# A change to a kernel

A Trainium2 kernel in Tile for eight cores. Each change is traced through the code before it is run; then its result is given, and at the end why.

## The reference

~~~python
import jax, jax.numpy as jnp
from jax import lax
import numpy as np
D_MODEL = 1024
BATCH = 1
SEQ = 2048
DEPTH = 1
CHUNK = 64
MEM_LEN = 256
D_CONV = 3 * D_MODEL // 8
CONV_K = 31
D_POOL = 3 * D_MODEL // 8
POOL_WINDOWS = (2, 4, 8, 16)
N_POOL_GROUPS = len(POOL_WINDOWS)
POOL_GROUP = D_POOL // N_POOL_GROUPS
D_MEM = D_MODEL - D_CONV - D_POOL
N_MEM_HEADS = 4
MEM_HEAD_DIM = D_MEM // N_MEM_HEADS
D_MIX = D_CONV + D_POOL + D_MEM
D_IN = 2 * D_CONV + D_POOL + D_MEM
D_FF = 11 * D_MODEL // 4
FFN_K = 3
LN_EPS = 1e-5
DEEPNORM_ALPHA = (2.0 * DEPTH) ** 0.25
DEEPNORM_BETA = (8.0 * DEPTH) ** -0.25
kernel_name = "hybrid_conv_pool_memxattn_deepnorm_encoder"
def layer_norm(x, g, b):
    xf = x.astype(jnp.float32)
    mu = jnp.mean(xf, axis=-1, keepdims=True)
    var = jnp.mean(jnp.square(xf - mu), axis=-1, keepdims=True)
    return ((xf - mu) * lax.rsqrt(var + LN_EPS) * g.astype(jnp.float32) + b.astype(jnp.float32)).astype(x.dtype)
def causal_depthwise_conv(u, w, b):
    k, c = w.shape
    y = lax.conv_general_dilated(
        u, w[:, None, :].astype(u.dtype), window_strides=(1,), padding=[(k - 1, 0)],
        dimension_numbers=("NWC", "WIO", "NWC"), feature_group_count=c)
    return y + b.astype(u.dtype)
def pool_mixer(u, w_pool, scale):
    s = u.shape[1]
    uf = u.astype(jnp.float32)
    c = jnp.cumsum(uf, axis=1)
    maxw = max(POOL_WINDOWS)
    cp = jnp.pad(c, ((0, 0), (maxw, 0), (0, 0)))
    t1 = jnp.arange(1, s + 1, dtype=jnp.float32)[:, None]
    outs = []
    for g, w in enumerate(POOL_WINDOWS):
        lo, hi = g * POOL_GROUP, (g + 1) * POOL_GROUP
        win_sum = c[:, :, lo:hi] - cp[:, maxw - w:maxw - w + s, lo:hi]
        outs.append(win_sum / jnp.minimum(t1, float(w)) - uf[:, :, lo:hi])
    d = jnp.stack(outs, axis=2).astype(u.dtype)
    y = jnp.einsum("bsgc,gcd->bsgd", d, w_pool).reshape(u.shape)
    return y * scale
def memory_cross_attention(q, mem, w_mk, w_mv):
    b, s, _ = q.shape
    m = mem.shape[1]
    qh = q.reshape(b, s, N_MEM_HEADS, MEM_HEAD_DIM)
    kh = (mem @ w_mk).reshape(b, m, N_MEM_HEADS, MEM_HEAD_DIM)
    vh = (mem @ w_mv).reshape(b, m, N_MEM_HEADS, MEM_HEAD_DIM)
    scores = jnp.einsum("bshd,bmhd->bhsm", qh, kh).astype(jnp.float32) * (MEM_HEAD_DIM ** -0.5)
    probs = jax.nn.softmax(scores, axis=-1).astype(vh.dtype)
    o = jnp.einsum("bhsm,bmhd->bshd", probs, vh)
    return o.reshape(b, s, D_MEM)
def mixer(x, mem, w_in, conv_w, conv_b, conv_ln_g, conv_ln_b, pool_w, pool_scale, w_mk, w_mv, w_out):
    h = x @ w_in
    a_val = h[..., :D_CONV]
    a_gate = h[..., D_CONV:2 * D_CONV]
    p_in = h[..., 2 * D_CONV:2 * D_CONV + D_POOL]
    q = h[..., 2 * D_CONV + D_POOL:]
    a = a_val * jax.nn.sigmoid(a_gate)
    a = causal_depthwise_conv(a, conv_w, conv_b)
    a = jax.nn.silu(layer_norm(a, conv_ln_g, conv_ln_b))
    p = pool_mixer(p_in, pool_w, pool_scale)
    mo = memory_cross_attention(q, mem, w_mk, w_mv)
    return jnp.concatenate([a, p, mo], axis=-1) @ w_out
def conv_ffn(x, w_up, ffn_conv_w, ffn_conv_b, w_down):
    u = causal_depthwise_conv(x @ w_up, ffn_conv_w, ffn_conv_b)
    g = u[..., :D_FF]
    v = u[..., D_FF:]
    return (jax.nn.silu(g) * v) @ w_down
def setup_float32(seed: int = 0) -> dict:
    key = jax.random.key(0)
    ks = jax.random.split(key, 24)
    f32 = jnp.float32
    nrm = lambda k, shape, s: jax.random.normal(k, shape, f32) * s
    L = DEPTH
    return {
        "x": nrm(ks[0], (BATCH, SEQ, D_MODEL), 1.0),
        "mem": nrm(ks[1], (BATCH, MEM_LEN, D_MODEL), 1.0),
        "ln0_g": 1.0 + nrm(ks[2], (D_MODEL,), 0.02),
        "ln0_b": nrm(ks[3], (D_MODEL,), 0.02),
        "w_in": nrm(ks[4], (L, D_MODEL, D_IN), D_MODEL ** -0.5),
        "conv_w": nrm(ks[5], (L, CONV_K, D_CONV), CONV_K ** -0.5),
        "conv_b": nrm(ks[6], (L, D_CONV), 0.02),
        "conv_ln_g": 1.0 + nrm(ks[7], (L, D_CONV), 0.02),
        "conv_ln_b": nrm(ks[8], (L, D_CONV), 0.02),
        "pool_w": nrm(ks[9], (L, N_POOL_GROUPS, POOL_GROUP, POOL_GROUP), POOL_GROUP ** -0.5),
        "pool_scale": 1.0 + nrm(ks[10], (L, D_POOL), 0.1),
        "w_mk": nrm(ks[11], (L, D_MODEL, D_MEM), D_MODEL ** -0.5),
        "w_mv": nrm(ks[12], (L, D_MODEL, D_MEM), D_MODEL ** -0.5 * DEEPNORM_BETA),
        "w_out": nrm(ks[13], (L, D_MIX, D_MODEL), D_MIX ** -0.5 * DEEPNORM_BETA),
        "ln1_g": 1.0 + nrm(ks[14], (L, D_MODEL), 0.02),
        "ln1_b": nrm(ks[15], (L, D_MODEL), 0.02),
        "w_up": nrm(ks[16], (L, D_MODEL, 2 * D_FF), D_MODEL ** -0.5),
        "ffn_conv_w": nrm(ks[17], (L, FFN_K, 2 * D_FF), FFN_K ** -0.5),
        "ffn_conv_b": nrm(ks[18], (L, 2 * D_FF), 0.02),
        "w_down": nrm(ks[19], (L, D_FF, D_MODEL), D_FF ** -0.5 * DEEPNORM_BETA),
        "ln2_g": 1.0 + nrm(ks[20], (L, D_MODEL), 0.02),
        "ln2_b": nrm(ks[21], (L, D_MODEL), 0.02),
    }
def reference_float32(x, mem, ln0_g, ln0_b, w_in, conv_w, conv_b, conv_ln_g, conv_ln_b, pool_w, pool_scale,
              w_mk, w_mv, w_out, ln1_g, ln1_b, w_up, ffn_conv_w, ffn_conv_b, w_down, ln2_g, ln2_b):
    x = layer_norm(x, ln0_g, ln0_b)
    for l in range(DEPTH):
        y = mixer(x, mem, w_in[l], conv_w[l], conv_b[l], conv_ln_g[l], conv_ln_b[l],
                  pool_w[l], pool_scale[l], w_mk[l], w_mv[l], w_out[l])
        x = layer_norm(DEEPNORM_ALPHA * x + y, ln1_g[l], ln1_b[l])
        y = conv_ffn(x, w_up[l], ffn_conv_w[l], ffn_conv_b[l], w_down[l])
        x = layer_norm(DEEPNORM_ALPHA * x + y, ln2_g[l], ln2_b[l])
    return x
_drawn_inputs = setup_float32
def setup_float32(seed=0):
    import zlib
    import numpy as np
    out = dict(_drawn_inputs(seed))
    spreads = {}
    factors = {'mem': 3.846,
     'ln0_g': 2.669,
     'ln0_b': 2.992,
     'conv_b': 7.414,
     'conv_ln_g': 40.429,
     'conv_ln_b': 44.094,
     'w_mk': 4.455,
     'w_mv': 3.731,
     'ln1_g': 2.757,
     'ln1_b': 2.748,
     'ffn_conv_b': 6.926,
     'ln2_g': 8.744,
     'ln2_b': 8.128}
    for name, (base, spread) in spreads.items():
        noise = np.random.default_rng([zlib.crc32(name.encode()), seed]).standard_normal(out[name].shape)
        drawn = base * np.exp(spread * noise) if base else spread * noise
        out[name] = __import__('jax').numpy.asarray(drawn.astype(out[name].dtype))
    for name, factor in factors.items():
        out[name] = (out[name] * factor).astype(out[name].dtype)
    return out
def setup_inputs():
    return {k: jnp.asarray(v).astype(jnp.bfloat16) for k, v in setup_float32(0).items()}
def reference(**inputs):
    out = reference_float32(**{k: v.astype(jnp.float32) for k, v in inputs.items()})
    return jax.tree.map(lambda v: v.astype(jnp.bfloat16), out)
~~~

## The kernel

This version passes the check below. Parts that the changes do not touch are left out, as marked.

~~~python
from contextlib import ExitStack
import ml_dtypes
import numpy as np
from concourse import bass, mybir
from concourse.libnrt import (
    PhysicalAddress,
    get_dma_mask_from_physical,
    logical_to_physical_core_id,
)
A = mybir.AluOpType
F = mybir.ActivationFunctionType
E = mybir.EngineType
BF = mybir.dt.bfloat16
F32 = mybir.dt.float32
AX = mybir.AxisListType
ALPHA = 2.0 ** 0.25
EPS = 1e-5
WINDOWS = (2, 4, 8, 16)
KC = 31
T = 256
HALO = 32
NW = T + HALO
MEM = 32
GROUPS = [list(range(8))]
def input_shard_spec():
# ... lines 26 to 45 stand in the diff
    return full, first, halo
def _peer(arm, rank):
    logical = arm.logical - arm.logical % 8 + rank
    return logical_to_physical_core_id(logical, arm.node_id_4, trn_type="TRN2")
def _mask(src, dst):
    return get_dma_mask_from_physical(src, dst)
def _send(tcc, arm, rank, dst, src, sem):
    me, to = int(arm) % 128, _peer(arm, rank)
    pa = PhysicalAddress.from_phys(to)
    tcc.remote_dma(
        dst,
        src,
        remote_sem=sem,
        pid=pa.pnc,
        routing_id=pa.rid,
        dma_engine_mask=_mask(me, to),
    )
def _arrivals(arm, ranks):
    me = int(arm) % 128
    return sum(bin(_mask(_peer(arm, r), me)).count("1") for r in ranks)
def kernel(tc, ins, outs):
    nc = tc.nc
# ... lines 68 to 75 stand in the diff
    pm = np.concatenate([np.tile(np.eye(128 // g), (g, g)) / g for g in (2, 4)], axis=1)
    t_pm = nc.inline_tensor(pm.astype(np.float32), name="t_pm")
    ctx = ExitStack()
    cp = ctx.enter_context(tc.sbuf_pool(name="const", bufs=1))
    ev = ctx.enter_context(tc.sbuf_pool(name="work", bufs=2))
    ps = ctx.enter_context(tc.psum_pool(name="ps", bufs=8))
    def ct(shape, dt, name):
        return cp.tile(shape, dt, name=name)
    early = ExitStack()
    ep = early.enter_context(tc.sbuf_pool(name="early", bufs=1))
    def et(shape, dt, name):
        return ep.tile(shape, dt, name=name)
    x = ins["x"][0]
    xt = [et([128, 1024], BF, f"xt{i}") for i in range(2)]
    ident = ct([128, 128], BF, "ident")
    mem = et([MEM, 1024], BF, "mem")
    wk = et([128, 8, 256], BF, "wk")
    wv = et([128, 8, 256], BF, "wv")
    w_in = et([128, 8, 1408], BF, "w_in")
    wi = ins["w_in"][0].rearrange("(k p) n -> p k n", p=128)
    vecA = et([16, 128], BF, "vecA")
    vecB = et([28, 128], BF, "vecB")
    cw = et([32, 384], BF, "cw")
    wT = et([128, 12, 8], BF, "wT")
# ... lines 100 to 109 stand in the diff
    def small(eng, dst, nm):
        src = ins[nm][:] if nm.startswith("ln0") else ins[nm][0]
        eng.dma_start(out=dst, in_=src.rearrange("(r f) -> r f", f=128))
    wiv = lambda a, b, lo, hi: nc.sync.dma_start(out=w_in[:, a:b, lo:hi], in_=wi[:, a:b, lo:hi])
    vrow = {"ln0_g": 0, "ln0_b": 8, "ln1_g": 0, "ln1_b": 8, "conv_b": 16, "conv_ln_g": 19, "conv_ln_b": 22, "pool_scale": 25}
    nc.vector.memset(wp[:], 0.0)
    nc.vector.memset(wT[:], 0.0)
# ... lines 117 to 146 stand in the diff
        nc.sync.dma_start(out=fvec[:, 0:3, :], in_=ins["ffn_conv_w"][0].rearrange("k (c f) -> c k f", f=128))
        nc.sync.dma_start(out=fvec[:, 3, :], in_=ins["ffn_conv_b"][0].rearrange("(c f) -> c f", f=128))
    def load_pool_w():
        pw = ins["pool_w"][0]
        for slot, g, lo, n, at in (
# ... lines 152 to 158 stand in the diff
    def load_up(b):
        t = ev.tile([128, 8, 2, 256], BF, name="wup", bufs=6)
        for h in range(2):
            nc.sync.dma_start(out=t[:, :, h, :], in_=wup_src[:, :, h, 256 * b : 256 * (b + 1)])
        wup.append(t)
    def load_down(a, b):
        nc.sync.dma_start(out=wd[:, a:b], in_=wd_src[:, a:b])
    def bank(shape=(128, 1024)):
        return ps.tile(list(shape), BF, name="pt", tag="b")
    def mmbank(shape=(128, 512)):
        return ps.tile(list(shape), F32, name="mm", tag="b")
    def finish_stats(mv, n, eps):
        nc.vector.tensor_scalar(out=mv[:n, 2:3], in0=mv[:n, 1:2], scalar1=eps, scalar2=None, op0=A.add)
        nc.gpsimd.tensor_tensor(out=mv[:n, 3:4], in0=mv[:n, 2:3], in1=half[:n], op=A.pow)
    def stats(chunks, n=128, eps=EPS):
        st = ev.tile([128, 2, 6], F32, name="st", bufs=4)
        mv = ev.tile([128, 6], F32, name="mv", bufs=4)
        for i, c in enumerate(chunks):
            nc.vector.bn_stats(out=st[:n, i], in_=c)
        nc.vector.bn_aggr(out=mv[:n, 0:2], in_=st[:n, 0 : len(chunks)])
        finish_stats(mv, n, eps)
        return mv[:n, 0:1], mv[:n, 3:4], mv
    def minus_mu_rs(mv, n=128):
        nc.vector.scalar_tensor_tensor(out=mv[:n, 4:5], in0=mv[:n, 0:1], scalar=-1.0, in1=mv[:n, 3:4], op0=A.mult, op1=A.mult)
        return mv[:n, 4:5]
    def normalize(dst, src, mu, rs):
        nc.vector.tensor_scalar(out=dst, in0=src, scalar1=mu, scalar2=rs, op0=A.subtract, op1=A.mult)
    def gb(nm, k):
        v = v_a if nm == "ln0" else v_t
        return (v[:, vrow[nm + "_g"] + k : vrow[nm + "_g"] + k + 1], v[:, vrow[nm + "_b"] + k : vrow[nm + "_b"] + k + 1])
    v_a = ct([128, 16], F32, "v_a")
    v_t = ct([128, 28], F32, "v_t")
    Wd = et([128, 96, 32], BF, "Wd")
# ... lines 192 to 227 stand in the diff
            nc.tensor.matmul(p_[32 * j : 32 * j + 32, 32 * g : 32 * g + KC], cw[0:KC, 32 * g : 32 * g + 32],
                             ident[0:KC, 0:KC], start=True, stop=True, tile_position=(0, 32 * j))
    for j in range(4):
        nc.scalar.activation(
            out=wT[32 * j : 32 * j + 32, :, j // 3 : 8],
            in_=p_[32 * j : 32 * j + 32, 0:384].rearrange("p (g k) -> p g k", k=32)[:, :, (2 - j) % 4 : 31 : 4],
            func=F.Copy, scale=0.5,
        )
    nc.gpsimd.tensor_tensor(
        out=Wd[:],
        in0=i4[:].unsqueeze(1).to_broadcast([128, 96, 32]),
# ... lines 239 to 279 stand in the diff
    for c in range(2):
        for k in range(8):
            nc.tensor.matmul(p_[:, MEM * c : MEM * c + MEM], wk[:, k, 128 * c : 128 * c + 128], memT[:, k, :],
                             start=(k == 0), stop=(k == 7))
    nc.vector.tensor_copy(out=kv[:, 0:64], in_=p_[:, 0:64])
    p_ = mmbank()
    for k in range(8):
        for j in range(4):
            h = 2 * (j % 2) + j // 2
# ... lines 289 to 310 stand in the diff
        for k in range(8):
# ... lines 312 to 333 stand in the diff
    mixT = et([128, 8, 256], BF, "mixT")
    dT = et([96, 4, 256], BF, "dT")
    yT = et([128, 3, 256], BF, "yT")
    sT = et([128, 3, 256], BF, "sT")
# ... lines 338 to 347 stand in the diff
        for c in range(2):
            for hh in range(2):
                nc.tensor.matmul(S[hh][:, 256 * c : 256 * c + 256],
                                 qT[64 * hh : 64 * hh + 64, c, 128 * t : 128 * t + 128],
                                 kv_all[64 * hh : 64 * hh + 64, :, MEM * c : MEM * c + MEM], start=True, stop=True)
        sm = ev.tile([128, 4, 4], F32, name="sm")
        for hh in range(2):
            nc.vector.tensor_reduce(out=sm[:, 0, 2 * hh : 2 * hh + 2], in_=S[hh][:].rearrange("p (c m) -> p c m", c=2),
# ... lines 356 to 379 stand in the diff
            hh, c = j // 2, j % 2
            nc.scalar.activation(out=P[t][:, j, :], in_=S[hh][:, 256 * c : 256 * c + 256], func=F.Exp,
                                 scale=0.125, bias=sm[:, 1, j : j + 1], accum_out=sm[:, 2, j : j + 1])
        nc.vector.reciprocal(out=sm[:, 3, :], in_=sm[:, 2, :])
        for j in range(4):
            nc.vector.tensor_scalar(out=Pn[t][:, :, j, :], in0=P[t][:, j, :].rearrange("p (r m) -> p r m", m=MEM),
                                    scalar1=sm[:, 3, j : j + 1], scalar2=1.0 / ALPHA, op0=A.mult, op1=A.mult)
    def attn_T(t):
        p_ = bank()
        for r in range(8):
            nc.tensor.transpose(p_[:, 128 * r : 128 * r + 128], Pn[t][:, r].rearrange("p j m -> p (j m)"), ident[:])
        dst, src = PT[:, :, 128 * t : 128 * t + 128], p_[:].rearrange("p (r t) -> p r t", r=8)
        if t:
            nc.vector.tensor_copy(out=dst, in_=src)
        else:
            nc.scalar.activation(out=dst, in_=src, func=F.Copy)
    softmax(0)
    for q in range(3):
        nc.vector.tensor_scalar(out=yT[:, q, :], in0=cbk[q][:, 0:256], scalar1=v_t[:, cb + q : cb + q + 1], scalar2=None, op0=A.add)
    softmax(1)
    for c, parts in enumerate((((0, 0), (1, 1)), ((2, 1), (3, 2)), ((4, 2), (5, 3)))):
        p_ = mmbank()
        for n, (slot, g) in enumerate(parts):
            nc.tensor.matmul(p_[:, 0:256], wp[:, slot, :], dT[:, g, :], start=(n == 0), stop=(n == 1))
        nc.scalar.activation(out=mixT[:, 3 + c, :], in_=p_[:, 0:256], func=F.Copy,
                             scale=v_t[:, vrow["pool_scale"] + c : vrow["pool_scale"] + c + 1])
    attn_T(0)
    nc.scalar.activation(out=dummy[:, 0:1], in_=sms[1][1][0:1, 2, 3:4], func=F.Silu)
    cl = []
    for t in range(2):
        p_ = bank()
        for q in range(3):
            nc.tensor.transpose(p_[:, 128 * q : 128 * q + 128], yT[:, q, 128 * t : 128 * t + 128], ident[:])
        cl.append((p_, stats([p_[:, 0:384]])))
    attn_T(1)
    yn = []
    for p_, (mu, rs, _) in cl:
        y_ = ev.tile([128, 384], BF, name="yn")
        normalize(y_[:], p_[:, 0:384], mu, rs)
        yn.append(y_)
    x1T = ct([128, 8, 256], BF, "x1T")
    xn1 = [ct([128, 1024], BF, f"xn1{i}") for i in range(2)]
    zb = {}
    def out_mm(t, n, ks, start, stop):
        if start:
            zb[t, n] = mmbank()
        p_ = zb[t, n]
        for j, k in enumerate(ks):
            nc.tensor.matmul(p_[:], mixT[:, k, 128 * t : 128 * t + 128], w_out[:, k, 512 * n : 512 * n + 512],
                             start=(start and j == 0), stop=(stop and k == ks[-1]))
            if start and j == 0:
                for i in range(4):
                    nc.tensor.matmul(p_[:, 128 * i : 128 * i + 128],
                                     x0T[:, 4 * n + i, 128 * t : 128 * t + 128], ident[:],
                                     start=False, stop=False, skip_group_check=True)
    for n in range(2):
        out_mm(0, n, (3, 4, 5), True, False)
    o_ = [mmbank() for _ in range(2)]
    for r in range(8):
        for j in range(4):
            hh, c = j // 2, j % 2
            nc.tensor.matmul(o_[c][64 * hh : 64 * hh + 64, 0:256], kv_all[32 * j : 32 * j + 32, r, 64:128],
                             PT[32 * j : 32 * j + 32, r, :], start=(r == 0), stop=(r == 7), tile_position=(32 * j, 64 * hh))
    for c in range(2):
        nc.vector.tensor_copy(out=mixT[:, 6 + c, :], in_=o_[c][:, 0:256])
    for t in range(2):
        p2 = bank()
        for q in range(3):
            nc.tensor.transpose(p2[:, 128 * q : 128 * q + 128], yn[t][:, 128 * q : 128 * q + 128], ident[:])
        for q in range(3):
            nc.scalar.activation(out=sT[:, q, 128 * t : 128 * t + 128], in_=p2[:, 128 * q : 128 * q + 128], func=F.Silu,
                                 scale=v_t[:, cg + q : cg + q + 1], bias=v_t[:, cbb + q : cbb + q + 1])
        nc.vector.tensor_scalar(out=mixT[:, 0:3, 128 * t : 128 * t + 128], in0=sT[:, :, 128 * t : 128 * t + 128],
                                scalar1=1.0 / ALPHA, scalar2=None, op0=A.mult)
    for n in range(2):
        out_mm(0, n, (6, 7), False, False)
    inner.close()
    for b in range(6):
        load_up(b)
    nc.sync.dma_start(out=pmat[:], in_=t_pm[:, :])
    rows = {}
    for nm in ("ln2_g", "ln2_b"):
        for G in (2, 4):
            w, n = 1024 // G, 128 // G
            rows[nm, G] = ct([128, w], BF, f"row_{nm}_{G}")
            for q in range(G):
                nc.sync.dma_start(out=rows[nm, G][n * q : n * q + n, :], in_=ins[nm][0][w * q : w * q + w].partition_broadcast(n))
    p_ = bank()
    for v in range(4):
        nc.tensor.transpose(p_[:, 44 * v : 44 * v + 44], fvec[:, v, :], ident[0:44, 0:44])
    nc.vector.tensor_copy(out=fv[:].rearrange("p v c -> p (v c)"), in_=p_[:, 0:176])
    nc.vector.tensor_scalar(out=fv[:, :, 22:44], in0=fv[:, :, 22:44], scalar1=1.0 / ALPHA, scalar2=None, op0=A.mult)
    EPS1 = EPS / ALPHA**2
    def ln1(t):
        z = [zb[t, n] for n in range(2)]
        mu, rs, mv = stats([z[0][:], z[1][:]], eps=EPS1)
        nmr = minus_mu_rs(mv)
        normalize(xn1[t][:, 0:512], z[0][:], mu, rs)
        nc.scalar.activation(out=xn1[t][:, 512:1024], in_=z[1][:], func=F.Identity, scale=rs, bias=nmr)
    def ln1_T(t):
        for n in range(2):
            p_ = bank()
            for i in range(4):
                k = 4 * n + i
                nc.tensor.transpose(p_[:, 128 * i : 128 * i + 128], xn1[t][:, 128 * k : 128 * k + 128], ident[:])
            for i in range(4):
                k = 4 * n + i
                g_, b_ = gb("ln1", k)
                dst, src = x1T[:, k, 128 * t : 128 * t + 128], p_[:, 128 * i : 128 * i + 128]
                if n == 0:
                    nc.vector.tensor_scalar(out=dst, in0=src, scalar1=g_, scalar2=b_, op0=A.mult, op1=A.add)
                else:
                    nc.scalar.activation(out=dst, in_=src, func=F.Identity, scale=g_, bias=b_)
# ... lines 493 to 503 left out
    lp = ctx.enter_context(tc.sbuf_pool(name="late", bufs=1, reuse_waits="tile"))
# ... lines 505 to 514 left out
    def up_mm(i, lo, hi):
        if i not in banks:
            banks[i] = mmbank()
        w = wup[i // 2]
        for h in range(2):
            for k in (0, 4, 1, 5, 2, 6, 3, 7):
                nc.tensor.matmul(banks[i][:, 256 * h + lo : 256 * h + hi],
                                 w[:, k, h, 128 * (i % 2) : 128 * (i % 2) + 128], x1T[:, k, lo:hi],
                                 start=(k == 0), stop=(k == 7))
    def up_post(i):
# ... lines 525 to 527 left out
        a = [ev.tile([128, 256], F32, name=f"acc{h}", bufs=3) for h in range(2)]
        a0 = ev.tile([128, 256], F32, name="acc2", bufs=3)
        r = [ev.tile([128, 256], BF, name=f"accb{h}", bufs=3) for h in range(2)]
        for h in range(2):
            c = 22 * h + i
            nc.scalar.activation(out=a[h][:], in_=u[:, h, :], func=F.Identity, scale=fv[:, 2, c : c + 1], bias=fv[:, 3, c : c + 1])
        c = 22 + i
        nc.scalar.activation(out=a0[:, 2:256], in_=u[:, 1, 0:254], func=F.Copy, scale=fv[:, 0, c : c + 1])
        for h in range(2):
            c = 22 * h + i
            nc.vector.scalar_tensor_tensor(out=a[h][:, 2:256], in0=u[:, h, 1:255], scalar=fv[:, 1, c : c + 1],
                                           in1=a[h][:, 2:256], op0=A.mult, op1=A.add)
        nc.vector.scalar_tensor_tensor(out=r[0][:, 2:256], in0=u[:, 0, 0:254], scalar=fv[:, 0, i : i + 1],
                                       in1=a[0][:, 2:256], op0=A.mult, op1=A.add)
        nc.gpsimd.tensor_tensor(out=r[1][:, 2:256], in0=a[1][:, 2:256], in1=a0[:, 2:256], op=A.add)
        sg = ev.tile([128, 256], BF, name="sg", bufs=3)
        nc.scalar.activation(out=sg[:, 2:256], in_=r[0][:, 2:256], func=F.Silu)
        nc.gpsimd.tensor_tensor(out=hT[:, i, 2:256], in0=sg[:, 2:256], in1=r[1][:, 2:256], op=A.mult)
# ... lines 546 to 564 left out
    with tc.collective(replica_groups=GROUPS, shared_outs=[uprev[:]], sems=1) as tcc:
        for arm in tc.SwitchCoreId([E.Pool]):
            r = arm.logical % 8
            if r < 7:
                _send(tcc, arm, r + 1, uprev[:], ulast[:], tcc.sems[0])
            else:
                tcc.wait_entry_barrier(synchronizes=[uprev[:]])
            if r > 0:
                tcc.wait_inc(tcc.sems[0], _arrivals(arm, [r - 1]), acquire=[uprev[:]])
# ... lines 574 to 582 left out
    nc.vector.tensor_tensor(out=fix[:], in0=V[:, :, 0:2], in1=fvb(0), op=A.mult)
    nc.vector.tensor_tensor(out=tmp[:], in0=V[:, :, 1:3], in1=fvb(1), op=A.mult)
    nc.vector.tensor_tensor(out=fix[:], in0=fix[:], in1=tmp[:], op=A.add)
    nc.vector.tensor_tensor(out=tmp[:], in0=V[:, :, 2:4], in1=fvb(2), op=A.mult)
    nc.vector.tensor_tensor(out=fix[:], in0=fix[:], in1=tmp[:], op=A.add)
    nc.vector.tensor_tensor(out=fix[:], in0=fix[:], in1=fvb(3), op=A.add)
    sgx = ct([128, 22, 2], F32, "sgx")
    nc.scalar.activation(out=sgx[:], in_=fix[:, 0:22, :], func=F.Silu)
    nc.vector.tensor_tensor(out=hT[:, :, 0:2], in0=sgx[:], in1=fix[:, 22:44, :], op=A.mult)
    PIECES = ((192, 2), (128, 2), (64, 2), (32, 4), (0, 4))
    every = [lp.tile([128, 8, 1024 // G], BF, name=f"every{i}") for i, (_, G) in enumerate(PIECES)]
    ov = out[0].rearrange("(r t) d -> t r d", r=8)
    pz = {}
    def down_stats(i):
        st = ev.tile([128, 6], F32, name="st2")
        mv = ev.tile([128, 2], F32, name="mv2")
        nc.vector.bn_stats(out=st[:], in_=pz[i][:, 0 : 1024 // PIECES[i][1]])
        nc.vector.bn_aggr(out=mv[:], in_=st[:])
        nc.vector.scalar_tensor_tensor(out=mv[:, 1:2], in0=mv[:, 0:1], scalar=mv[:, 0:1], in1=mv[:, 1:2], op0=A.mult, op1=A.add)
        return mv
    def down_norm(i, mv):
        G = PIECES[i][1]
        w = 1024 // G
        c_ = mmbank()
        nc.tensor.matmul(c_[:, 0:2], pmat[:, 128 * (G // 4) : 128 * (G // 4) + 128], mv[:], start=True, stop=True)
        cs = ev.tile([128, 2], F32, name="cs")
        rs = ev.tile([128, 3], F32, name="rs")
        nc.vector.tensor_copy(out=cs[:], in_=c_[:, 0:2])
        nc.vector.scalar_tensor_tensor(out=rs[:, 0:1], in0=cs[:, 0:1], scalar=cs[:, 0:1], in1=cs[:, 1:2], op0=A.mult, op1=A.subtract)
        nc.scalar.activation(out=rs[:, 1:2], in_=rs[:, 0:1], func=F.Sqrt, scale=-1.0, bias=eps1[:])
        zg = ev.tile([128, w], F32, name=f"zg{G}")
        nc.vector.scalar_tensor_tensor(out=zg[:], in0=pz[i][:, 0:w], scalar=cs[:, 0:1], in1=rows["ln2_g", G][:], op0=A.subtract, op1=A.mult)
        nc.vector.reciprocal(out=rs[:, 2:3], in_=rs[:, 1:2])
        nc.vector.scalar_tensor_tensor(out=every[i][:, 0], in0=zg[:], scalar=rs[:, 2:3], in1=rows["ln2_b", G][:], op0=A.mult, op1=A.add)
    with tc.collective(replica_groups=GROUPS, shared_outs=[e[:] for e in every], sems=len(PIECES), stream="down") as tcc:
        def gather(i):
# ... lines 619 to 621 left out
            engs = [E.Pool] + ([E.SP, E.Activation] if last else [] if i == 3 else [E.SP])
            for arm in tc.SwitchCoreId(engs):
                r = arm.logical % 8
                if r == 0:
                    if i == 0:
                        tcc.wait_entry_barrier(synchronizes=[every[i][:]])
                    tcc.wait_inc(tcc.sems[i], _arrivals(arm, range(1, 8)), acquire=[every[i][:]])
# ... lines 629 to 631 left out
                else:
                    _send(tcc, arm, 0, every[i][:, r], every[i][:, 0], tcc.sems[i])
        mv = None
        for i, (t0, G) in enumerate(PIECES):
            n, w = 128 // G, 1024 // G
            pz[i] = p_ = mmbank()
            with tc.manual_schedule(engines={E.PE, E.DVE, E.Activation}):
                for k in range(22):
                    for c in range(G):
                        nc.tensor.matmul(p_[n * c : n * c + n, 0:w], hT[:, k, t0 : t0 + n], wd[:, k, w * c : w * c + w],
                                         start=(k == 0), stop=(k == 21), tile_position=(0, n * c))
                    if k == 0:
                        for m in range(w // 128):
                            for c in range(G):
                                nc.tensor.matmul(p_[n * c : n * c + n, 128 * m : 128 * m + 128],
                                                 x1T[:, c * w // 128 + m, t0 : t0 + n], ident[:], start=False, stop=False,
                                                 tile_position=(0, n * c), skip_group_check=True)
                    if k == (0, 9, 9, 12, 9)[i] and i:
                        down_norm(i - 1, mv)
                mv = down_stats(i)
            if i:
                gather(i - 1)
        with tc.manual_schedule(engines={E.PE, E.DVE, E.Activation}):
# ... lines 655 to 657 left out
~~~

## The check

Each version is built for the chip and then run in the instruction-level simulator with its race detector on. The run must end, and the outputs must be finite and agree with the reference within bounds. A version can fail by a data race, a semaphore race, a deadlock, NaN or inf, wrong values, a read of memory that it has not written, or a refusal by the build. The simulator fills memory that was never written with NaN and refuses most reads of bytes that still belong to an earlier tile. Tile gives a tile its slot at its first write; tiles of one tag take their slots in the order in which the code first writes them, while other ready work may be reordered; a deadlock over slots is found when the kernel is built. The race detector takes semaphore waits and drains, with what follows from them, as order. Queue order serves between TensorE's matmuls and transposes, except in the row-tile case below; on another engine it does not order a compute instruction's write after an earlier compute instruction's read, whatever the distance. It also counts as data races, when nothing orders them, two engines on one PSUM bank and 32-partition quadrant, reads included; two matmuls from different row tiles of one tiling mode into one bank and quadrant; and two Pool instructions in which different Q7 cores both read or both write the same 16 partitions, the cores being counted from each operand's start partition. A wait on an engine's compute instruction covers its earlier compute instructions. Most reads of SBUF or PSUM bytes last written under another tensor's name are refused, padding included.

## Change 1, to the kernel above

~~~diff
--- before.py
+++ after.py
@@ -26,20 +26,19 @@
     tokens = (None, ("core_a", "core_b", "hbm"), None)
     return {"x": tokens, "mem": tokens}
 def _pool_tables():
-    full = np.zeros((128, 4, 256), np.float32)
-    first = np.zeros((2, 128, 4, 16), np.float32)
+    full = np.zeros((128, 4, 160), np.float32)
+    first = np.zeros((2, 128, 4, 128), np.float32)
     halo = np.zeros((32, 4, 32), np.float32)
     for g, w in enumerate(WINDOWS):
-        for t in range(256):
+        for t in range(160):
             for s in range(max(0, t - w + 1), min(t + 1, 128)):
                 full[s, g, t] += 1.0 / w
-                if t < 16:
+                if t < 128:
                     first[0, s, g, t] += 1.0 / min(t + 1, w)
             if t < 128:
                 full[t, g, t] -= 1.0
-            if t < 16:
                 first[0, t, g, t] -= 1.0
-        first[1, :, g] = full[:, g, 0:16]
+        first[1, :, g] = full[:, g, 0:128]
         for t in range(32):
             for s in range(t - w + 1, 0):
                 halo[32 + s, g, t] += 1.0 / w
@@ -68,8 +67,8 @@
     bf16 = ml_dtypes.bfloat16
     out = outs[0]
     full, first, halo = _pool_tables()
-    t_full = nc.inline_tensor(full.reshape(128, 1024).astype(bf16), name="t_full")
-    t_first = nc.inline_tensor(first.reshape(256, 64).astype(bf16), name="t_first")
+    t_full = nc.inline_tensor(full.reshape(128, 640).astype(bf16), name="t_full")
+    t_first = nc.inline_tensor(first.reshape(256, 512).astype(bf16), name="t_first")
     t_halo = nc.inline_tensor(halo.reshape(32, 128).astype(bf16), name="t_halo")
     t_id = nc.inline_tensor(np.eye(128).astype(bf16), name="t_id")
     t_i4 = nc.inline_tensor(np.tile(np.eye(32), (4, 1)).astype(bf16), name="t_i4")
@@ -100,10 +99,9 @@
     i4 = et([128, 32], BF, "i4")
     w_out = et([128, 8, 1024], BF, "w_out")
     wo = ins["w_out"][0].rearrange("(k p) n -> k p n", p=128)
-    tb0 = et([128, 4, 256], BF, "tb0")
-    tb1 = et([128, 4, 128], BF, "tb1")
-    tbF = et([128, 4, 16], BF, "tbF")
-    tbh = et([128, 4, 256], BF, "tbh")
+    tb0 = et([128, 4, 160], BF, "tb0")
+    tbA = et([128, 4, 128], BF, "tbA")
+    tbh = et([128, 4, 32], BF, "tbh")
     wp = et([96, 6, 128], BF, "wp")
     fvec = et([44, 4, 128], BF, "fvec")
     pmat = ct([128, 256], F32, "pmat")
@@ -117,30 +115,33 @@
     nc.vector.memset(tbh[:], 0.0)
     half = ct([128, 1], F32, "half")
     nc.vector.memset(half[:], -0.5)
+    dummy = et([1, 2], F32, "dummy")
     for i in range(2):
         nc.sync.dma_start(out=xt[i][:], in_=x[128 * i : 128 * i + 128, :])
     nc.scalar.dma_start(out=ident[:], in_=t_id[:, :])
+    nc.scalar.dma_start(out=cw[:KC, :], in_=ins["conv_w"][0])
     for nm in ("ln0_g", "ln0_b"):
         small(nc.scalar, vecA[vrow[nm] : vrow[nm] + 8, :], nm)
-    nc.scalar.dma_start(out=cw[:KC, :], in_=ins["conv_w"][0])
     nc.scalar.dma_start(out=i4[:], in_=t_i4[:, :])
     for k in range(0, 8, 2):
         wiv(k, k + 2, 0, 768)
         if k == 0:
             nc.sync.dma_start(out=mem[:], in_=ins["mem"][0])
-    wiv(0, 8, 768, 1152)
     nc.sync.dma_start(out=wk[:], in_=ins["w_mk"][0].rearrange("(k p) n -> p k n", p=128))
     nc.sync.dma_start(out=wv[:], in_=ins["w_mv"][0].rearrange("(k p) n -> p k n", p=128))
-    wiv(0, 8, 1152, 1408)
+    wiv(0, 4, 768, 1152)
+    wiv(4, 8, 768, 1152)
+    wiv(0, 4, 1152, 1408)
+    wiv(4, 8, 1152, 1408)
     nc.sync.dma_start(out=tb0[:].rearrange("p g t -> p (g t)"), in_=t_full[:, :])
     pid = nc.sync.partition_id()
     nc.sync.dma_start(
-        out=tbF[:],
+        out=tbA[:],
         in_=t_first[bass.ds((pid + 7) // 8 * 128, 128), :].rearrange("p (g t) -> p g t", g=4),
     )
     for nm, n in (("conv_b", 3), ("conv_ln_g", 3), ("conv_ln_b", 3), ("pool_scale", 3), ("ln1_g", 8), ("ln1_b", 8)):
         small(nc.gpsimd, vecB[vrow[nm] : vrow[nm] + n, :], nm)
-    nc.gpsimd.dma_start(out=tbh[96:128, :, 0:32], in_=t_halo[:, :].rearrange("p (g t) -> p g t", g=4))
+    nc.gpsimd.dma_start(out=tbh[96:128], in_=t_halo[:, :].rearrange("p (g t) -> p g t", g=4))
     def load_rest():
         nc.sync.dma_start(out=w_out[:, 3:8], in_=wo[3:8].rearrange("k p n -> p k n"))
         nc.sync.dma_start(out=w_out[:, 0:3], in_=wo[0:3].rearrange("k p n -> p k n"))
@@ -152,7 +153,7 @@
             (0, 0, 0, 96, 0), (1, 1, 0, 32, 96), (2, 1, 32, 64, 0),
             (3, 2, 0, 64, 64), (4, 2, 64, 32, 0), (5, 3, 0, 96, 32),
         ):
-            nc.gpsimd.dma_start(out=wp[:, slot, at : at + n], in_=pw[g, :, lo : lo + n])
+            nc.sync.dma_start(out=wp[:, slot, at : at + n], in_=pw[g, :, lo : lo + n])
     wup_src = ins["w_up"][0].rearrange("(k p) (h n) -> p k h n", p=128, h=2)
     wd_src = ins["w_down"][0].rearrange("(k p) n -> p k n", p=128)
     wup = []
@@ -192,36 +193,36 @@
     fv = ct([128, 4, 44], F32, "fv")
     region = ctx.enter_context(ExitStack())
     region.enter_context(tc.manual_schedule(engines={E.PE, E.Pool, E.SP}))
+    inner = ctx.enter_context(ExitStack())
+    inner.enter_context(tc.manual_schedule(engines={E.DVE, E.Activation}))
+    load_pool_w()
     warm = bank()
     def keep_warm(n):
         for _ in range(n):
             nc.tensor.transpose(warm[:, 0:128], ident[:], ident[:])
     xn = [et([128, 1024], BF, f"xn{i}") for i in range(2)]
     x0T = et([128, 8, T], BF, "x0T")
-    for i in range(2):
-        mu, rs, _ = stats([xt[i][:, 0:512], xt[i][:, 512:1024]])
-        normalize(xn[i][:], xt[i][:], mu, rs)
-    keep_warm(24)
-    p_ = bank()
-    nc.tensor.transpose(p_[:, 0:16], vecA[:], ident[0:16, 0:16])
-    nc.vector.tensor_copy(out=v_a[:], in_=p_[:, 0:16])
-    load_pool_w()
-    keep_warm(12)
-    def x0_T(t, n):
-        p_ = bank()
-        for i in range(4):
-            k = 4 * n + i
-            nc.tensor.transpose(p_[:, 128 * i : 128 * i + 128], xn[t][:, 128 * k : 128 * k + 128], ident[:])
-        for i in range(4):
-            k = 4 * n + i
-            g_, b_ = gb("ln0", k)
-            dst, src = x0T[:, k, 128 * t : 128 * t + 128], p_[:, 128 * i : 128 * i + 128]
-            if n:
-                nc.vector.tensor_scalar(out=dst, in0=src, scalar1=g_, scalar2=b_, op0=A.mult, op1=A.add)
-            else:
-                nc.scalar.activation(out=dst, in_=src, func=F.Identity, scale=g_, bias=b_)
-    x0_T(0, 0)
-    x0_T(0, 1)
+    aH = et([128, 3, HALO], BF, "aH")
+    aL = et([128, 3, HALO], BF, "aL")
+    ph = et([128, 384], BF, "ph")
+    nc.vector.memset(aH[:], 0.0)
+    nc.vector.memset(ph[:], 0.0)
+    st0 = [ev.tile([128, 2, 6], F32, name="st", bufs=4) for _ in range(2)]
+    mv0 = [ev.tile([128, 6], F32, name="mv", bufs=4) for _ in range(2)]
+    def bn0(i, h):
+        nc.vector.bn_stats(out=st0[i][:, h], in_=xt[i][:, 512 * h : 512 * h + 512])
+        if h:
+            nc.vector.bn_aggr(out=mv0[i][:, 0:2], in_=st0[i][:])
+            finish_stats(mv0[i], 128, EPS)
+    def norm0(i):
+        normalize(xn[i][:], xt[i][:], mv0[i][:, 0:1], mv0[i][:, 3:4])
+    nc.scalar.activation(out=dummy[:, 0:1], in_=half[0:1, :], func=F.Tanh)
+    bn0(0, 0)
+    bn0(0, 1)
+    bn0(1, 0)
+    norm0(0)
+    bn0(1, 1)
+    keep_warm(15)
     p_ = mmbank()
     for g in range(12):
         for j in range(4):
@@ -239,41 +240,49 @@
         in1=wT[:].rearrange("p g m -> p (g m)").unsqueeze(2).to_broadcast([128, 96, 32]),
         op=A.mult,
     )
+    p_ = bank()
+    nc.tensor.transpose(p_[:, 0:16], vecA[:], ident[0:16, 0:16])
+    nc.vector.tensor_copy(out=v_a[:], in_=p_[:, 0:16])
+    def x0_T(t):
+        both = [bank(), bank()]
+        for k in range(8):
+            nc.tensor.transpose(both[k // 2 % 2][:, 128 * k : 128 * k + 128], xn[t][:, 128 * k : 128 * k + 128], ident[:])
+        for k in range(8):
+            g_, b_ = gb("ln0", k)
+            dst, src = x0T[:, k, 128 * t : 128 * t + 128], both[k // 2 % 2][:, 128 * k : 128 * k + 128]
+            if k == 4 and t == 0:
+                norm0(1)
+            if k // 2 % 2:
+                nc.vector.tensor_scalar(out=dst, in0=src, scalar1=g_, scalar2=b_, op0=A.mult, op1=A.add)
+            else:
+                nc.scalar.activation(out=dst, in_=src, func=F.Identity, scale=g_, bias=b_)
+    gl = {}
+    def glu(ks, lo, hi):
+        for k in ks:
+            for c in (3, 0, 4, 1, 5, 2):
+                if c not in gl:
+                    gl[c] = mmbank()
+                nc.tensor.matmul(gl[c][:, lo:hi], w_in[:, k, 128 * c : 128 * c + 128], x0T[:, k, lo:hi],
+                                 start=(k == 0), stop=(k == 7))
+    x0_T(0)
+    keep_warm(6)
     memT = et([128, 8, MEM], BF, "memT")
     def mem_T():
         p_ = bank()
         for k in range(8):
             nc.tensor.transpose(p_[:, MEM * k : MEM * k + MEM], mem[:, 128 * k : 128 * k + 128], ident[0:MEM, 0:MEM])
         nc.scalar.activation(out=memT[:].rearrange("p k t -> p (k t)"), in_=p_[:, 0 : 8 * MEM], func=F.Copy)
-    gl = [mmbank() for _ in range(6)]
-    for t in range(2):
-        for n, k in enumerate((0, 4, 1, 5, 2, 6, 3, 7)):
-            for c in (3, 0, 4, 1, 5, 2):
-                nc.tensor.matmul(gl[c][:, 128 * t : 128 * t + 128], w_in[:, k, 128 * c : 128 * c + 128],
-                                 x0T[:, k, 128 * t : 128 * t + 128], start=(n == 0), stop=(n == 7))
-            if t == 0 and n in (4, 6):
-                x0_T(1, n // 2 - 2)
-            if t == 1 and n == 5:
-                mem_T()
+    glu(range(5), 0, 128)
+    x0_T(1)
+    glu(range(5, 8), 0, 128)
+    mem_T()
+    glu(range(8), 128, 256)
     a2T = et([128, 3, T + 4], BF, "a2T")
     for q in range(3):
         tg = ev.tile([128, T], BF, name="tg")
         nc.scalar.activation(out=tg[:], in_=gl[3 + q][:, :T], func=F.Tanh, scale=0.5)
         nc.vector.scalar_tensor_tensor(out=a2T[:, q, 0:T], in0=tg[:], scalar=1.0, in1=gl[q][:, :T], op0=A.add, op1=A.mult)
-    pp = [et([128, 384], BF, f"pp{t}") for t in range(2)]
-    aH = et([128, 3, HALO], BF, "aH")
-    aL = et([128, 3, HALO], BF, "aL")
-    ph = et([128, 384], BF, "ph")
-    nc.vector.memset(aH[:], 0.0)
-    nc.vector.memset(ph[:], 0.0)
-    def pool_in(t):
-        p_ = mmbank()
-        for k in range(8):
-            nc.tensor.matmul(p_[:, 0:384], x0T[:, k, 128 * t : 128 * t + 128], w_in[:, k, 768:1152],
-                             start=(k == 0), stop=(k == 7))
-        nc.scalar.activation(out=pp[t][:], in_=p_[:, 0:384], func=F.Copy)
     nc.vector.tensor_copy(out=aL[:], in_=a2T[:, :, T - HALO : T])
-    pool_in(1)
     kv = et([128, 128], BF, "kv")
     kv_all = et([128, 8, 128], BF, "kv_all")
     p_ = mmbank()
@@ -289,22 +298,46 @@
             nc.tensor.matmul(p_[32 * j : 32 * j + 32, 0:64], memT[:, k, :], wv[:, k, 64 * h : 64 * h + 64],
                              start=(k == 0), stop=(k == 7), tile_position=(0, 32 * j))
     nc.vector.tensor_copy(out=kv[:, 64:128], in_=p_[:, 0:64])
+    aR = et([128, 12, NW], BF, "aR")
+    def aR_at(i, j, lo, hi):
+        return aR[32 * j : 32 * j + 32].rearrange("p (q i) t -> p q i t", i=4)[:, :, i, lo:hi]
+    for i in range(4):
+        for j in range(4):
+            dst, src = aR_at(i, j, HALO + j, NW), a2T[32 * i : 32 * i + 32, :, 0 : T - j]
+            if j == 3:
+                nc.scalar.activation(out=dst, in_=src, func=F.Copy)
+            else:
+                nc.vector.tensor_copy(out=dst, in_=src)
+    p_ = bank()
+    nc.tensor.transpose(p_[:, 0:28], vecB[:], ident[0:28, 0:28])
+    nc.vector.tensor_copy(out=v_t[:], in_=p_[:, 0:28])
+    ps_ = vrow["pool_scale"]
+    nc.vector.tensor_scalar(out=v_t[:, ps_ : ps_ + 3], in0=v_t[:, ps_ : ps_ + 3], scalar1=1.0 / ALPHA, scalar2=None, op0=A.mult)
+    pp = [et([128, 384], BF, f"pp{t}") for t in range(2)]
+    pb = [mmbank() for _ in range(2)]
+    def pool_in(t, ks):
+        for k in ks:
+            nc.tensor.matmul(pb[t][:, 0:384], x0T[:, k, 128 * t : 128 * t + 128], w_in[:, k, 768:1152],
+                             start=(k == 0), stop=(k == 7))
+    for ks in (range(4), range(4, 8)):
+        for t in (1, 0):
+            pool_in(t, ks)
+    for t in (1, 0):
+        nc.scalar.activation(out=pp[t][:], in_=pb[t][:, 0:384], func=F.Copy)
     with tc.collective(replica_groups=GROUPS, shared_outs=[kv_all[:], aH[:], ph[96:128, :]], sems=3) as tcc:
+        tcc.remote_dma_broadcast_einops(kv_all[:], kv[:], remote_sem=tcc.sems[2], repeat="R p f -> S p R f")
         for arm in tc.SwitchCoreId([E.Pool]):
             r = arm.logical % 8
             if r < 7:
                 _send(tcc, arm, r + 1, aH[:], aL[:], tcc.sems[0])
                 _send(tcc, arm, r + 1, ph[96:128, :], pp[1][96:128, :], tcc.sems[1])
-            else:
-                tcc.wait_entry_barrier(synchronizes=[aH[:]])
             if r > 0:
                 tcc.wait_inc(tcc.sems[0], _arrivals(arm, [r - 1]), acquire=[aH[:]])
+        tcc.wait_inc(tcc.sems[2], 16, acquire=[kv_all[:]])
+        for arm in tc.SwitchCoreId([E.Pool]):
+            r = arm.logical % 8
+            if r > 0:
                 tcc.wait_inc(tcc.sems[1], _arrivals(arm, [r - 1]), acquire=[ph[96:128, :]])
-        tcc.remote_dma_broadcast_einops(kv_all[:], kv[:], remote_sem=tcc.sems[2], repeat="R p f -> S p R f")
-        tcc.wait_inc(tcc.sems[2], 16, acquire=[kv_all[:]])
-    nc.vector.tensor_tensor(out=w_out[0:1, 3, 0:2], in0=aL[0:1, 0, 0:2], in1=pp[1][0:1, 0:2], op=A.add)
-    nc.vector.tensor_tensor(out=w_out[0:1, 3, 0:2], in0=kv[0:1, 0:2], in1=kv[0:1, 64:66], op=A.add)
-    load_rest()
     qT = et([128, 2, 256], BF, "qT")
     p_ = mmbank()
     for c in range(2):
@@ -312,22 +345,8 @@
             nc.tensor.matmul(p_[:, 256 * c : 256 * c + 256], w_in[:, k, 1152 + 128 * c : 1280 + 128 * c],
                              x0T[:, k, :], start=(k == 0), stop=(k == 7))
     nc.scalar.activation(out=qT[:].rearrange("p a b -> p (a b)"), in_=p_[:], func=F.Copy)
-    p_ = bank()
-    nc.tensor.transpose(p_[:, 0:28], vecB[:], ident[0:28, 0:28])
-    nc.vector.tensor_copy(out=v_t[:], in_=p_[:, 0:28])
-    ps_ = vrow["pool_scale"]
-    nc.vector.tensor_scalar(out=v_t[:, ps_ : ps_ + 3], in0=v_t[:, ps_ : ps_ + 3], scalar1=1.0 / ALPHA, scalar2=None, op0=A.mult)
-    aR = et([128, 12, NW], BF, "aR")
-    def aR_at(i, j, lo, hi):
-        return aR[32 * j : 32 * j + 32].rearrange("p (q i) t -> p q i t", i=4)[:, :, i, lo:hi]
-    for i in range(4):
-        for j in range(4):
-            dst, src = aR_at(i, j, HALO + j, NW), a2T[32 * i : 32 * i + 32, :, 0 : T - j]
-            if j == 3 or (i, j) == (3, 2):
-                nc.scalar.activation(out=dst, in_=src, func=F.Copy)
-            else:
-                nc.vector.tensor_copy(out=dst, in_=src)
-    pool_in(0)
+    nc.scalar.activation(out=w_out[0:1, 3, 0:2], in_=qT[0:1, 0, 0:2], func=F.Copy)
+    load_rest()
     for i in range(4):
         for j in range(4):
             nc.vector.tensor_copy(out=aR_at(i, j, 4, HALO + j), in_=aH[32 * i : 32 * i + 32, :, 4 - j : HALO])
@@ -338,10 +357,15 @@
     PT = et([128, 8, 256], BF, "PT")
     P = [et([128, 4, 256], BF, f"P{t}") for t in range(2)]
     Pn = [et([128, 8, 4, MEM], BF, f"Pn{t}") for t in range(2)]
-    dummy = et([1, 2], F32, "dummy")
     cb, cg, cbb = vrow["conv_b"], vrow["conv_ln_g"], vrow["conv_ln_b"]
-    inner = ctx.enter_context(ExitStack())
-    inner.enter_context(tc.manual_schedule(engines={E.DVE, E.Activation}))
+    cbk = [mmbank() for _ in range(3)]
+    def conv(q):
+        for m in range(8):
+            for i in range(4):
+                g = 4 * q + i
+                nc.tensor.matmul(cbk[q][32 * i : 32 * i + 32, 0:256], Wd[:, 8 * g + m, :], aR[:, g, 4 + 4 * m : 260 + 4 * m],
+                                 start=(m == 0), stop=(m == 7), tile_position=(0, 32 * i))
+    conv(0)
     sms = []
     for t in range(2):
         S = [mmbank() for _ in range(2)]
@@ -356,24 +380,22 @@
                                     axis=AX.X, op=A.max)
             nc.vector.tensor_scalar(out=sm[:, 1, 2 * hh : 2 * hh + 2], in0=sm[:, 0, 2 * hh : 2 * hh + 2], scalar1=-0.125,
                                     scalar2=None, op0=A.mult)
-            if t == 0 and hh == 0:
-                nc.vector.tensor_copy(out=tb1[:], in_=tb0[:, :, 0:128])
-                nc.vector.tensor_copy(out=tb0[:, :, 0:16], in_=tbF[:])
         sms.append((S, sm))
-    for g in range(4):
-        p_ = mmbank()
-        nc.tensor.matmul(p_[0:96, 0:256], pp[0][:, 96 * g : 96 * g + 96], tb0[:, g, :], start=True, stop=False)
-        nc.tensor.matmul(p_[0:96, 128:256], pp[1][:, 96 * g : 96 * g + 96], tb1[:, g, :], start=False, stop=False,
-                         skip_group_check=True)
-        nc.tensor.matmul(p_[0:96, 0:256], ph[:, 96 * g : 96 * g + 96], tbh[:, g, :], start=False, stop=True)
-        nc.scalar.activation(out=dT[:, g, :], in_=p_[0:96, 0:256], func=F.Copy)
-    cbk = [mmbank() for _ in range(3)]
-    for m in range(8):
-        for q in range(3):
-            for i in range(4):
-                g = 4 * q + i
-                nc.tensor.matmul(cbk[q][32 * i : 32 * i + 32, 0:256], Wd[:, 8 * g + m, :], aR[:, g, 4 + 4 * m : 260 + 4 * m],
-                                 start=(m == 0), stop=(m == 7), tile_position=(0, 32 * i))
+    conv(1)
+    conv(2)
+    win = [mmbank() for _ in range(2)]
+    for h in range(2):
+        for g in range(4):
+            w_ = win[h][0:96, 128 * g : 128 * g + 128]
+            cols = slice(96 * g, 96 * g + 96)
+            if h:
+                nc.tensor.matmul(w_, pp[1][:, cols], tb0[:, g, 0:128], start=(g == 0), stop=False, skip_group_check=True)
+                nc.tensor.matmul(w_[:, 0:32], pp[0][:, cols], tb0[:, g, 128:160], start=False, stop=(g == 3), skip_group_check=True)
+            else:
+                nc.tensor.matmul(w_, pp[0][:, cols], tbA[:, g, :], start=(g == 0), stop=False, skip_group_check=True)
+                nc.tensor.matmul(w_[:, 0:32], ph[:, cols], tbh[:, g, :], start=False, stop=(g == 3), skip_group_check=True)
+        nc.scalar.activation(out=dT[:, :, 128 * h : 128 * h + 128],
+                             in_=win[h][0:96, :].rearrange("p (g t) -> p g t", g=4), func=F.Copy)
     def softmax(t):
         S, sm = sms[t]
         for j in range(4):
~~~

### Trace

1. Hunks in order.
- `_pool_tables`: `full` becomes 160 wide, `first` 128 wide. `t_full` is 128x640, `t_first` 256x512.
- Tiles: `tb0` [128,4,160], new `tbA` [128,4,128], `tbh` [128,4,32]; `tb1` and `tbF` go.
- Loads: `dummy` is allocated earlier, `cw` loads earlier, `w_in` is split differently, and `load_pool_w` goes from gpsimd to sync.
- `inner` (manual order of DVE and Activation) opens much earlier. LN0 is written out as `bn0`/`norm0`, and `x0_T` uses two banks of tag "b".
- `glu` replaces the loop over `gl`. `aH`, `ph`, `pp`, `aR` and `v_t` move, and `pool_in` uses two banks `pb`.
- Collective: the broadcast comes first, rank 7's `wait_entry_barrier` goes, and the wait on `sems[1]` moves to a second switch.
- `w_out` gets a one-row Activation write from `qT` in place of two DVE adds. `conv(q)` is split around the scores, and the window matmuls use banks `win[0]` and `win[1]`.

2. Tables, by hand. For t=0, w=2, `full` gets s=0 at 1/2, and `first[0]` gets 1/min(1,2)=1. Both then subtract 1 at (0,0) under `if t < 128`, because the removed `if t < 16` leaves its body inside that block. For t=127, s is 126 and 127. For t=142, w=16, s=127 only; from t=143 the columns are zero. So 160 columns hold every spill into the next 128 tokens. `first[1, :, g] = full[:, g, 0:128]` matches shapes. For `tbA`, `(pid + 7) // 8 * 128` gives row 0 for pid 0 and row 128 for pids 1 to 7; 128 rows of 512 split as (4,128).

3. Are the window sums right? For h=0: `pp[0]` with `tbA`, plus `ph` with `tbh` on the first 32 columns. For h=1: `pp[1]` with `tb0[:, g, 0:128]`, plus `pp[0]` with `tb0[:, g, 128:160]` on 32 columns. That is local band plus spill, as before. `tbh` is zeroed and only rows 96:128 are loaded; `ph` is zeroed, so rank 0 adds nothing.

4. Written bits in `win[h]`. Only g=0 has `start=True`, which clears the bank over three quadrants (96 partitions). At g=0, columns 0:128 overwrite, then 0:32 add. At g=1, columns 128:256 still have clear bits, so the first matmul overwrites and the second adds on 128:160. At g=3, 384:512 go likewise. The Trainium skill's PSUM page gives this as a working idiom: `first_mm` only on the first matmul, with later groups on disjoint columns. The Activation copy reads 96x512, all written. Its destination `dT[:, :, 128 * h : ...]` is [96,4,128], matching the rearranged source.

5. `glu`: k=0..4 on columns 0:128, then `x0_T(1)`, then k=5..7, then all eight on 128:256. Does the second `start` at k=0 damage the first half? It clears bits but not data, and the first half has already ended at k=7. Nothing is added there afterwards, so the values stand.

6. Slots of tag "b" (eight), with PE, DVE and Activation all in code order. Live tiles:
- `warm` 1; `cw` bank 2, freed by the four `wT` activations; `vecA` bank, freed by `v_a`.
- `x0_T(0)`: `warm` + 2 = 3. `keep_warm(6)` is the last printed use of `warm`.
- `glu`: six, then `x0_T(1)` two more: exactly 8. Both go once their eight evacuations end, before `mem_T` takes one.
- Then the `gl` banks go at the `a2T` writes; kv banks, `vecB` bank, two `pb` and the `qT` bank pass through with room.
- `cbk[0]`, four `S`, `cbk[1]`, `cbk[2]`: 7. `win[0]` makes 8. Does `win[1]` make 9? The `dT` copy for h=0 stands before the h=1 matmuls and needs only PE work already issued, so `win[0]` is free when `win[1]` is first written.
- `softmax(0)` and the `yT` adds free banks before the pool projection's `mmbank` needs them.
Peak 8, with no cycle. Whether omitted lines use `warm` again is not visible.

7. Does early manual ordering invert any engine's dependency? `norm0(1)` sits on DVE at k=4 of `x0_T(0)`. It waits on the Pool `pow` of `finish_stats(mv0[1])`, which precedes `Wd` on Pool and needs only `bn0(1,1)`, earlier on DVE. `keep_warm` needs `ident` alone. SP: `load_pool_w` waits on the DVE memset of `wp`, issued first; `load_rest` waits on the Activation write to `w_out`, which needs `qT`, which needs no SP work behind it. Every wait points to earlier code.

8. PSUM sharing in `x0_T`. `both[k // 2 % 2]`: k=0,1,4,5 go to bank 0, read by Activation; k=2,3,6,7 to bank 1, read by DVE. All eight transposes precede every read, and same-bank pairs of engines are serialized, so Activation at k=0 also waits for the transpose at k=5. Each bank has a single reading engine, so no collision is seen.

9. Initialisation. `dummy` is written from `half[0:1, :]`, which is memset before. `mv0` columns 0:4 are written by `bn_aggr` and `finish_stats` before `norm0`. `aR` columns `HALO+j`..288 come from `a2T`, columns 4..`HALO+j` from `aH`; `conv` reads 4..288, at m=7 32..288. `conv(0)` stands after the halo copies. `v_t` is scaled before its use. The (3,2) copy moving to DVE is an ordinary SBUF copy. SBUF use shrinks.

10. Collective. Every core now first does `remote_dma_broadcast_einops(kv_all...)`. The removed `wait_entry_barrier` served rank 7, which sent nothing in its arm. Can a peer now write `aH` or `ph` before its memset? Both memsets precede the collective, both tiles are in `shared_outs`, and every rank, 7 included, enters through the broadcast, a remote write of its own. The sends follow it on Pool. The page does not state the barrier's exact scope; the printed form used an explicit barrier only where a core had no earlier send.

11. Waits. Rank r>0 waits `sems[0]`, then all wait `sems[2]` for 16, then r>0 waits `sems[1]` with `acquire=[ph[96:128, :]]`. Each semaphore has its own increments, with unchanged counts. `aH` copies, scores and `win[0]` each read after their own acquire. All sends precede all waits on each core, so no ring of cores blocks. Rank 0's arm of the second switch is empty; nothing printed forbids that.

12. Removed DVE adds read `aL`, `pp[1]` and `kv` only to delay `load_rest`. The new `w_out` write still lies under the later DMA of rows 3:8, which overwrites it entirely. None of the three sources is rewritten in the printed code.

13. No fault was found. The riskiest new access is the peers' write into `aH` and `ph` without rank 7's explicit barrier; both memsets precede the collective, with all three buffers in `shared_outs`. Next is the full use of eight banks, closed by the `dT` copy inside the `h` loop. The forecast is that the version passes.

Verdict before the run: it passes the check (chance of passing: 80 in 100).

### Result

The version passed the check.

## Why change 1 passed

A near version gave wrong values:

~~~text
AssertionError: relative error 5.826907e-01 > 2e-2
assert 0.582690671182555 < 0.02
~~~

From that version to this one (the hunks that bear on the fault; 10 others are left out):

~~~diff
--- before.py
+++ after.py
@@ -220,32 +223,5 @@
     norm0(0)
     bn0(1, 1)
-    keep_warm(24)
-    p_ = bank()
-    nc.tensor.transpose(p_[:, 0:16], vecA[:], ident[0:16, 0:16])
-    nc.vector.tensor_copy(out=v_a[:], in_=p_[:, 0:16])
-    def x0_T(t, n):
-        p_ = bank()
-        for i in range(4):
-            k = 4 * n + i
-            nc.tensor.transpose(p_[:, 128 * i : 128 * i + 128], xn[t][:, 128 * k : 128 * k + 128], ident[:])
-        for i in range(4):
-            k = 4 * n + i
-            g_, b_ = gb("ln0", k)
-            dst, src = x0T[:, k, 128 * t : 128 * t + 128], p_[:, 128 * i : 128 * i + 128]
-            if i % 2:
-                nc.vector.tensor_scalar(out=dst, in0=src, scalar1=g_, scalar2=b_, op0=A.mult, op1=A.add)
-            else:
-                nc.scalar.activation(out=dst, in_=src, func=F.Identity, scale=g_, bias=b_)
-    gl = {}
-    def glu(ks, lo, hi):
-        for k in ks:
-            for c in (3, 0, 4, 1, 5, 2):
-                if c not in gl:
-                    gl[c] = mmbank()
-                nc.tensor.matmul(gl[c][:, lo:hi], w_in[:, k, 128 * c : 128 * c + 128], x0T[:, k, lo:hi],
-                                 start=(k == 0), stop=(k == 7), skip_group_check=True)
-    x0_T(0, 0)
-    norm0(1)
-    x0_T(0, 1)
+    keep_warm(15)
     p_ = mmbank()
     for g in range(12):
@@ -265,4 +241,30 @@
         op=A.mult,
     )
+    p_ = bank()
+    nc.tensor.transpose(p_[:, 0:16], vecA[:], ident[0:16, 0:16])
+    nc.vector.tensor_copy(out=v_a[:], in_=p_[:, 0:16])
+    def x0_T(t):
+        both = [bank(), bank()]
+        for k in range(8):
+            nc.tensor.transpose(both[k // 2 % 2][:, 128 * k : 128 * k + 128], xn[t][:, 128 * k : 128 * k + 128], ident[:])
+        for k in range(8):
+            g_, b_ = gb("ln0", k)
+            dst, src = x0T[:, k, 128 * t : 128 * t + 128], both[k // 2 % 2][:, 128 * k : 128 * k + 128]
+            if k == 4 and t == 0:
+                norm0(1)
+            if k // 2 % 2:
+                nc.vector.tensor_scalar(out=dst, in0=src, scalar1=g_, scalar2=b_, op0=A.mult, op1=A.add)
+            else:
+                nc.scalar.activation(out=dst, in_=src, func=F.Identity, scale=g_, bias=b_)
+    gl = {}
+    def glu(ks, lo, hi):
+        for k in ks:
+            for c in (3, 0, 4, 1, 5, 2):
+                if c not in gl:
+                    gl[c] = mmbank()
+                nc.tensor.matmul(gl[c][:, lo:hi], w_in[:, k, 128 * c : 128 * c + 128], x0T[:, k, lo:hi],
+                                 start=(k == 0), stop=(k == 7))
+    x0_T(0)
+    keep_warm(6)
     memT = et([128, 8, MEM], BF, "memT")
     def mem_T():
@@ -271,11 +273,9 @@
             nc.tensor.transpose(p_[:, MEM * k : MEM * k + MEM], mem[:, 128 * k : 128 * k + 128], ident[0:MEM, 0:MEM])
         nc.scalar.activation(out=memT[:].rearrange("p k t -> p (k t)"), in_=p_[:, 0 : 8 * MEM], func=F.Copy)
-    glu((0, 1), 0, 128)
-    x0_T(1, 0)
-    glu((2, 3), 0, 128)
-    x0_T(1, 1)
-    glu((0, 1, 2, 3), 128, 256)
+    glu(range(5), 0, 128)
+    x0_T(1)
+    glu(range(5, 8), 0, 128)
     mem_T()
-    glu((4, 5, 6, 7), 0, 256)
+    glu(range(8), 128, 256)
     a2T = et([128, 3, T + 4], BF, "a2T")
     for q in range(3):
@@ -373,24 +382,19 @@
                                     scalar2=None, op0=A.mult)
         sms.append((S, sm))
-    for g in range(4):
-        p_ = mmbank()
-        for src, tab, lo, hi, at, start, stop in (
-            (pp[0], tbF, 0, 32, 0, True, False),
-            (pp[0], tb0, 32, 128, 32, True, True),
-            (pp[0], tb0, 128, 160, 128, True, False),
-            (pp[1], tb0, 0, 32, 128, False, True),
-            (pp[1], tb0, 32, 128, 160, True, True),
-            (ph, tbh, 0, 32, 0, False, True),
-        ):
-            nc.tensor.matmul(p_[0:96, at : at + hi - lo], src[:, 96 * g : 96 * g + 96], tab[:, g, lo:hi],
-                             start=start, stop=stop, skip_group_check=True)
-        nc.scalar.activation(out=dT[:, g, :], in_=p_[0:96, 0:256], func=F.Copy)
-    cbk = [mmbank() for _ in range(3)]
-    for m in range(8):
-        for q in range(3):
-            for i in range(4):
-                g = 4 * q + i
-                nc.tensor.matmul(cbk[q][32 * i : 32 * i + 32, 0:256], Wd[:, 8 * g + m, :], aR[:, g, 4 + 4 * m : 260 + 4 * m],
-                                 start=(m == 0), stop=(m == 7), tile_position=(0, 32 * i))
+    conv(1)
+    conv(2)
+    win = [mmbank() for _ in range(2)]
+    for h in range(2):
+        for g in range(4):
+            w_ = win[h][0:96, 128 * g : 128 * g + 128]
+            cols = slice(96 * g, 96 * g + 96)
+            if h:
+                nc.tensor.matmul(w_, pp[1][:, cols], tb0[:, g, 0:128], start=(g == 0), stop=False, skip_group_check=True)
+                nc.tensor.matmul(w_[:, 0:32], pp[0][:, cols], tb0[:, g, 128:160], start=False, stop=(g == 3), skip_group_check=True)
+            else:
+                nc.tensor.matmul(w_, pp[0][:, cols], tbA[:, g, :], start=(g == 0), stop=False, skip_group_check=True)
+                nc.tensor.matmul(w_[:, 0:32], ph[:, cols], tbh[:, g, :], start=False, stop=(g == 3), skip_group_check=True)
+        nc.scalar.activation(out=dT[:, :, 128 * h : 128 * h + 128],
+                             in_=win[h][0:96, :].rearrange("p (g t) -> p g t", g=4), func=F.Copy)
     def softmax(t):
         S, sm = sms[t]
~~~

The riskiest place is several accumulation groups in one PSUM bank. The rule is in the Trainium skill's PSUM page: `first_mm` clears the written bits of the whole 2 KiB bank over the quadrants written, and a later matmul without it overwrites where the bit is clear.

The passing version keeps to this. `glu(range(5), 0, 128)` and `glu(range(5, 8), 0, 128)` close the first half at k=7 before `glu(range(8), 128, 256)` issues its `start`. In the window sums only `start=(g == 0)` starts each `win[h]`; later groups use disjoint columns and find clear bits.

The near version broke the rule twice. There `glu((0, 1, 2, 3), 128, 256)` started while columns 0:128 held an open sum of k=0 to 3, so in `glu((4, 5, 6, 7), 0, 256)` k=4 overwrote that sum. In its window loop, three starts followed the `tbF` matmul, so `(ph, tbh, 0, 32, 0, False, True)` overwrote columns 0:32 and lost the `tbF` part. Both give finite wrong numbers, as in `relative error 5.826907e-01 > 2e-2`. The message names neither; how much each contributed was not run. Both near loops passed `skip_group_check=True`, which likely silenced a group check.

On a chip. No chip run of this version is shown, and a pass in the simulator leaves that open.

The trace in hindsight. Steps 4 and 5 decided it: they tested exactly the two places where the near version fails.

Step 11 is false in "Rank r>0 waits `sems[0]`, then all wait `sems[2]`": by default `wait_inc` executes nothing and holds no engine. What waits is, among others, this core's later accesses to the `acquire` buffers, so within this collective "no ring of cores blocks" holds for a simpler reason.

Step 10 closed on a guess about the barrier's scope after `wait_entry_barrier` went; the pass settles this for the check only. Step 6 left open a later use of `warm`; its recount stands (six `gl` banks plus two is 8, seven plus `win[0]` is 8), and the build found no deadlock.

To carry over. When matmul groups are reordered or packed into one PSUM bank, list every `start=True` in that bank and quadrant, and check that no earlier group there still has a matmul without `start` to come.
